# A change to a kernel

A Trainium2 kernel in Tile. Each change is traced through the code before it is run; then its result is given, and at the end why.

## The inputs

From the reference program:

~~~python
D_MODEL = 1024
BATCH = 1
SEQ = 512
DEPTH = 2
GRID_W = 64
CTX_LEN = 256
N_MIXERS = 4
HEAD_DIM = 64
GQA_HEADS = 16
GQA_KV_HEADS = 4
CONV_WIDTH = 31
DIFF_HEADS = 8
DIFF_V_DIM = 2 * HEAD_DIM
SWA_HEADS = 16
SWA_KV_HEADS = 4
WINDOW = 128
Q_BLOCK = 128
D_FF = 4 * D_MODEL
ROPE_THETA = 10000.0
EPS = 1e-6
NEG_INF = -1e30
kernel_name = 'hybrid_interleaved_dit_prefix_trunk'
_drawn_inputs = setup_inputs
def setup_inputs(seed: int = 0) -> dict:
    key = jax.random.key(seed)
    ks = iter(jax.random.split(key, 48))
    D = D_MODEL
    def nrm(shape, scale):
        return jax.random.normal(next(ks), shape, jnp.float32) * scale
    def gain(shape):
        return 1.0 + nrm(shape, 0.02)
    nA, nB, nC, nD = (_n_layers_of(m) for m in range(N_MIXERS))
    gqa_w = (GQA_HEADS + 2 * GQA_KV_HEADS) * HEAD_DIM
    swa_w = (SWA_HEADS + 2 * SWA_KV_HEADS) * HEAD_DIM
    return {
        'x': nrm((BATCH, SEQ, D), 1.0),
        'c': nrm((BATCH, D), 1.0),
        'ctx': nrm((BATCH, CTX_LEN, D), 1.0),
        'c_ctx': nrm((D,), 1.0),
        'norm1_g': gain((DEPTH, D)),
        'norm2_g': gain((DEPTH, D)),
        'mod_w': nrm((DEPTH, D, 6 * D), 0.5 * D ** -0.5),
        'mod_b': nrm((DEPTH, 6 * D), 0.02),
        'mlp_up': nrm((DEPTH, D, D_FF), D ** -0.5),
        'mlp_down': nrm((DEPTH, D_FF, D), D_FF ** -0.5),
        'gqa_w_qkv': nrm((nA, D, gqa_w), D ** -0.5),
        'gqa_q_g': gain((nA, HEAD_DIM)),
        'gqa_k_g': gain((nA, HEAD_DIM)),
        'gqa_w_o': nrm((nA, GQA_HEADS * HEAD_DIM, D), (GQA_HEADS * HEAD_DIM) ** -0.5),
        'conv_w_pw1': nrm((nB, D, 2 * D), D ** -0.5),
        'conv_b_pw1': nrm((nB, 2 * D), 0.02),
        'conv_w_dw': nrm((nB, CONV_WIDTH, D), CONV_WIDTH ** -0.5),
        'conv_b_dw': nrm((nB, D), 0.02),
        'conv_ln_g': gain((nB, D)),
        'conv_ln_b': nrm((nB, D), 0.02),
        'conv_w_pw2': nrm((nB, D, D), D ** -0.5),
        'conv_b_pw2': nrm((nB, D), 0.02),
        'diff_w_qkv': nrm((nC, D, 3 * DIFF_HEADS * DIFF_V_DIM), D ** -0.5),
        'diff_q_g': gain((nC, HEAD_DIM)),
        'diff_k_g': gain((nC, HEAD_DIM)),
        'diff_lam_q1': nrm((nC, HEAD_DIM), 0.1),
        'diff_lam_k1': nrm((nC, HEAD_DIM), 0.1),
        'diff_lam_q2': nrm((nC, HEAD_DIM), 0.1),
        'diff_lam_k2': nrm((nC, HEAD_DIM), 0.1),
        'diff_subln_g': gain((nC, DIFF_V_DIM)),
        'diff_w_o': nrm((nC, DIFF_HEADS * DIFF_V_DIM, D), (DIFF_HEADS * DIFF_V_DIM) ** -0.5),
        'swa_w_qkv': nrm((nD, D, swa_w), D ** -0.5),
        'swa_q_g': gain((nD, HEAD_DIM)),
        'swa_k_g': gain((nD, HEAD_DIM)),
        'swa_sink': nrm((nD, SWA_HEADS), 0.5),
        'swa_w_o': nrm((nD, SWA_HEADS * HEAD_DIM, D), (SWA_HEADS * HEAD_DIM) ** -0.5),
    }
def setup_inputs(seed=0):
    import zlib
    import numpy as np
    out = dict(_drawn_inputs(seed))
    spreads = {}
    factors = {'ctx': 5.129,
     'norm1_g': 8.0,
     'norm2_g': 4.345,
     'gqa_q_g': 8.0,
     'gqa_k_g': 8.0,
     'conv_b_pw1': 64.0,
     'conv_b_dw': 64.0,
     'conv_ln_g': 64.0,
     'conv_ln_b': 64.0,
     'conv_b_pw2': 64.0}
    for name, (base, spread) in spreads.items():
        noise = np.random.default_rng([zlib.crc32(name.encode()), seed]).standard_normal(out[name].shape)
        drawn = base * np.exp(spread * noise) if base else spread * noise
        out[name] = jnp.asarray(drawn.astype(out[name].dtype))
    for name, factor in factors.items():
        out[name] = (out[name] * factor).astype(out[name].dtype)
    return out
~~~

## The kernel

This version passes the check below. Parts that the changes do not touch are left out, as marked.

~~~python
from contextlib import ExitStack
import numpy as np
import concourse.bass as bass
import concourse.tile as tile
from concourse import mybir
from concourse._compat import with_exitstack
F32 = mybir.dt.float32
F32R = mybir.dt.float32r
AF = mybir.ActivationFunctionType
ALU = mybir.AluOpType
AX = mybir.AxisListType
PSUM = bass.MemoryType.PSUM
P = 128
D = 1024
NT = D // P
# ... lines 16 to 319 left out
for _n, _w in PAR:
    POFF[_n] = (_o, _w)
    _o += _w
NPAR = _o
HS = [slice(0, 256), slice(256, 512)]
CST = [("ident", P), ("cos", 4 * 32), ("sin", 4 * 32), ("qg", HD), ("kg", HD), ("i32", 32)]
COFF = {}
_o = 0
for _n, _w in CST:
    COFF[_n] = (_o, _w)
    _o += _w
NCST = _o
@with_exitstack
def trunk(ctx: ExitStack, tc: tile.TileContext, par, cst, xT, cT, modp, modt, wqkv, wo, up, down, pw1, wtoe, pw2, out):
    nc = tc.nc
    pers = ctx.enter_context(tc.tile_pool(name="pers", bufs=1))
    wraw = ctx.enter_context(tc.tile_pool(name="wraw", bufs=2))
    whl = ctx.enter_context(tc.tile_pool(name="whl", bufs=4))
    sm = ctx.enter_context(tc.tile_pool(name="sm", bufs=4))
    tp = ctx.enter_context(tc.tile_pool(name="tp", bufs=1))
    def tmp(n=512, dt=F32):
        return tp.tile([P, n], dt, tag="t", name="t", bufs=6)
    ps = ctx.enter_context(tc.tile_pool(name="ps", bufs=1, space=PSUM))
    rr = [0]
    def mm_bank():
        i = rr[0] % 5
        rr[0] += 1
        if i < 3:
            return ps.tile([P, 512], F32, tag="mm", name="mm", bufs=3)
        return ps.tile([P, 512], F32, tag="pv", name="pv", bufs=2)
    def sn_bank():
        return ps.tile([P, 512], F32, tag="sn", name="sn", bufs=3)
    def ms_bank():
        return ps.tile([P, 512], F32, tag="sn", name="sn", bufs=3)
    par_t = pers.tile([P, NPAR], F32, name="par_t")
    nc.sync.dma_start(par_t, par)
    def pcol(name, i=0, n=1):
        o, _ = POFF[name]
        return par_t[:, o + i:o + i + n]
    cst_t = pers.tile([P, NCST], F32, name="cst_t")
    ident = cst_t[:, 0:P]
    sel = pcol("sel", 0, 2)[0:4]
    ones = pers.tile([P, P], F32, name="ones")
# ... lines 363 to 370 stand in the diff
    sil = pers.tile([P, NT, 2], F32, name="sil")
    sil4 = pers.tile([P, NT * 4 + 96], F32R, name="sil4")
    nc.vector.memset(sil4[:, NT * 4:].bitcast(F32), 0.0)
    s4 = sil4[:, 0:NT * 4].rearrange("p (k q) -> p k q", q=4)
    cc = pcol("cc", 0, 16).rearrange("p (k q) -> p k q", q=2)
    nc.scalar.activation(sil, cc, AF.Exp, scale=-1.0)
    nc.vector.tensor_scalar(out=sil, in0=sil, scalar1=1.0, scalar2=None, op0=ALU.add)
    nc.vector.reciprocal(out=sil, in_=sil)
    nc.vector.tensor_tensor(out=sil, in0=sil, in1=cc, op=ALU.mult)
    nc.scalar.copy(s4[:, :, 0:2], sil)
    nc.vector.tensor_tensor(out=s4[:, :, 2:4], in0=sil, in1=s4[:, :, 0:2].bitcast(F32), op=ALU.subtract)
    hh, hl = [], []
    spare = [pers.tile([P, SEQ], F32, tag=f"{n}{j}", name="m2") for j in range(4, NT) for n in ("hh", "hl")]
    extra = [None, ()]
    def split_parts(raw, pos):
        res = []
        pool = whl
        if extra[0] is not None and pos in extra[1]:
            pool = extra[0]
        def cast(i):
            hi = pool.tile([P, 1024], F32R, tag="whi", name="whi", bufs=4)
            lo = pool.tile([P, 1024], F32R, tag="wlo", name="wlo", bufs=4)
            nc.scalar.copy(hi, raw[:, i * 1024:(i + 1) * 1024])
            res.append((hi, lo))
        def low(i, eng=nc.gpsimd if pos in POOLW else nc.vector):
            hi, lo = res[i]
            eng.tensor_tensor(out=lo, in0=raw[:, i * 1024:(i + 1) * 1024], in1=hi.bitcast(F32), op=ALU.subtract)
        def part(i, *e):
            cast(i)
            low(i, *e)
        def at(o, n):
            hi, lo = res[o // 1024]
            o %= 1024
            return hi[:, o:o + n], lo[:, o:o + n]
        return lambda *e: part(0, *e), lambda *e: part(1, *e), at, {f"{n}{i}": lambda f=f, i=i: f(i) for n, f in (("C", cast), ("L", low)) for i in range(2)}
    def split_pair(raw):
        at = {}
        res = {}
        cuts = ((0, 1024, ("a12", "a11")), (512, 1024, ("s2", "s1")), (0, 512, ("s4",)), (1024, 1024, ("s3", "a22")))
        a12, a11, a21, a22 = (raw[:, i * 512:(i + 1) * 512] for i in range(4))
        def cast(i):
            o, n, names = cuts[i]
            hi = extra[0].tile([P, 1024], F32R, tag="whi", name="whi", bufs=4)
            lo = extra[0].tile([P, 1024], F32R, tag="wlo", name="wlo", bufs=4)
            nc.scalar.copy(hi[:, :n], raw[:, o:o + n])
# ... lines 416 to 418 left out
        def low(i):
            o, n, _ = cuts[i]
            hi, lo = res[i]
            nc.vector.tensor_tensor(out=lo[:, :n], in0=raw[:, o:o + n], in1=hi[:, :n].bitcast(F32), op=ALU.subtract)
        def add(out, a, b, op=ALU.add):
# ... lines 424 to 431 left out
    def split(raw, pos):
        if pos in paired:
            at, steps = split_pair(raw)
# ... lines 435 to 437 left out
        first, second, at, _ = split_parts(raw, pos)
# ... lines 439 to 475 left out
    def w_load():
        raw = wraw.tile([P, 2048], F32, tag="raw", name="raw")
        nc.sync.dma_start(raw, wlist[wpos[0]])
        wpos[0] += 1
        return raw, wpos[0] - 1
# ... lines 481 to 483 left out
    def w_steps():
        if wpos[0] == len(wlist):
            return {}
        raw, pos = w_load()
        if pos in paired:
            at, steps = split_pair(raw)
        else:
            _, _, at, steps = split_parts(raw, pos)
        wready.append(at)
        return steps
    def w_next(ahead=1):
        while len(wready) < 1 + ahead and wpos[0] < len(wlist):
            w_fetch()
        return wready.pop(0)
    def w_prefetch(n):
        while len(wready) < n and wpos[0] < len(wlist):
            w_fetch()
    def rsqrt_small(v, n):
        s = sm.tile([P, 8], F32, tag="s1", name="s1")
        nc.scalar.activation(s[:, :n], v, AF.Ln)
        r0 = sm.tile([P, 8], F32, tag="s2", name="s2")
        nc.scalar.activation(r0[:, :n], s[:, :n], AF.Exp, scale=-0.5)
        t = sm.tile([P, 8], F32, tag="s3", name="s3")
        nc.vector.tensor_tensor(out=t[:, :n], in0=r0[:, :n], in1=r0[:, :n], op=ALU.mult)
        nc.vector.scalar_tensor_tensor(out=t[:, :n], in0=t[:, :n], scalar=-0.5, in1=v, op0=ALU.mult, op1=ALU.mult)
        r = sm.tile([P, 8], F32, tag="s4", name="s4")
        nc.vector.scalar_tensor_tensor(out=r[:, :n], in0=t[:, :n], scalar=1.5, in1=r0[:, :n], op0=ALU.add, op1=ALU.mult)
        return r
    def rstd_bcast(sqs, st, rb):
# ... lines 513 to 518 left out
        v = sm.tile([P, 8], F32, tag="s0", name="s0")
        nc.vector.tensor_scalar(out=v[:, :nt], in0=st[:, :nt], scalar1=EPS, scalar2=None, op0=ALU.add)
        r = rsqrt_small(v[:, :nt], nt)
        dg = tmp()
        nc.vector.tensor_tensor(
            out=dg[:, :nt * P].rearrange("p (t q) -> p t q", t=nt),
            in0=ident.unsqueeze(1).to_broadcast([P, nt, P]),
            in1=r[:, :nt].unsqueeze(2).to_broadcast([P, nt, P]), op=ALU.mult)
        nc.tensor.matmul(rb, lhsT=ones, rhs=dg[:, :nt * P], start=True, stop=True)
    class SqAcc:
# ... lines 529 to 531 left out
        def add(self, src, hf):
            s = tmp(256)
            nc.scalar.activation(s, src, AF.Square)
            if self.t[hf] is None:
                self.t[hf] = pers.tile([P, 256], F32, tag="sqa", name="sqa", bufs=4)
# ... lines 537 to 539 left out
    def norm_half(sq, hf, A, B, full=None):
# ... lines 541 to 543 left out
        rstd_bcast([sq.t[hf]], norm_half.sn[hf][:, 256:258], rb)
        for j in range(NT):
            modulate(x[j][:, HS[hf]], rb, A(j), B(j), hh[j][:, HS[hf]], hl[j][:, HS[hf]], 256)
            if full is not None and hf:
                nc.scalar.activation(full[j][:, HS[hf]], norm_half.t, AF.Identity, bias=B(j))
    fin = [None]
    def pair_gemm(evac, after, ticks=(0, 0, 0)):
        mod_run(ticks[0])
        ws = [w_next(1), w_next(1)]
        accs = [mm_bank() for _ in range(4)]
        for hf in range(2):
            hs = HS[hf]
            for k in range(NT):
                for i in range(4):
                    passes(accs[i][:, hs], *ws[i // 2](k * 256 + i % 2 * P, P), hh[k][:, hs], hl[k][:, hs],
                           k == 0, k == NT - 1)
            if evac is not None:
                for i in range(4):
                    evac(i, hf, accs[i][:, hs])
            mod_run(ticks[1 + hf])
            if after is not None:
                after(hf)
        return accs
    def modulate(src, rb, A, B, hi, lo, n):
        t = tmp()
        norm_half.t = t[:, :n]
        nc.vector.scalar_tensor_tensor(out=t[:, :n], in0=src, scalar=A, in1=rb[:, :n], op0=ALU.mult, op1=ALU.mult)
        nc.scalar.activation(hi, t[:, :n], AF.Identity, bias=B)
        nc.vector.scalar_tensor_tensor(out=lo, in0=t[:, :n], scalar=B, in1=hi.bitcast(F32), op0=ALU.add, op1=ALU.subtract)
    def passes(acc, ahi, alo, bhi, blo, first, last):
        nc.tensor.matmul(acc, lhsT=ahi, rhs=bhi, start=first, stop=False)
        nc.tensor.matmul(acc, lhsT=ahi, rhs=blo, start=False, stop=False)
        nc.tensor.matmul(acc, lhsT=alo, rhs=bhi, start=False, stop=last)
    mcol = pers.tile([P, 12, NT], F32, name="mcol")
    gcol = pers.tile([P, 12, NT], F32, name="gcol")
    modi = {}
    sbc = pers.tile([P, D], F32, name="sbc")
    def mod_slot(l, v):
        return l * 6 + v
    mod_raw = []
    def mod_fetch():
        if len(mod_raw) + mod_pos[0] < len(mod_units):
            idx, b, i = mod_units[mod_pos[0] + len(mod_raw)]
# ... lines 587 to 604 stand in the diff
        if b == 3 and i == 1:
            mod_final(l, v)
    def mod_final(l, v):
        s = mod_slot(l, v)
        mb = pcol("modb", l * 48 + v * 8, 8)
        nc.vector.tensor_tensor(out=mcol[:, s], in0=mcol[:, s], in1=mb, op=ALU.add)
        if v in (1, 4):
            g = pcol("n1g" if v == 1 else "n2g", l * 8, 8)
            nc.vector.scalar_tensor_tensor(out=gcol[:, s], in0=mcol[:, s], scalar=1.0, in1=g, op0=ALU.add, op1=ALU.mult)
# ... lines 614 to 627 stand in the diff
    def acol(l, v, j):
        return gcol[:, mod_slot(l, v), j:j + 1]
    def squares_hi(mp, at, key, r):
        ah = mp.tile([P, SEQ], F32R, tag="ah", name="ah", bufs=8)
        al = mp.tile([P, SEQ], F32R, tag="al", name="al", bufs=8)
        nc.scalar.activation(r, r, AF.Square)
        nc.scalar.copy(ah, r)
        at[key] = (ah, al)
        return ah, al
    def squares_lo(al, r, ah):
        nc.vector.tensor_tensor(out=al, in0=r, in1=ah.bitcast(F32), op=ALU.subtract)
    def squares(mp, at, key, r):
        ah, al = squares_hi(mp, at, key, r)
        squares_lo(al, r, ah)
    def relu2(mp, at, key, acc):
        r = tmp()
        nc.scalar.activation(r, acc, AF.Relu)
        squares(mp, at, key, r)
    def quads(mp, full):
        forms = {n: [mp.tile([P, 4, 256], F32R, name=f"{n}{e}") for e in "hl"] for n in ("t2", "t3", "t4")}
        first, second = HS
        def quad(j):
            b = {}
            for i in (j, j + 4):
                hf = slice(0, SEQ) if full is None else first
                b[i] = tmp() if full is None else full[i]
                nc.vector.tensor_tensor(out=b[i][:, hf], in0=hh[i][:, hf].bitcast(F32),
                                        in1=hl[i][:, hf].bitcast(F32), op=ALU.add)
            b11, b12, b21, b22 = (b[i][:, hs] for i in (j, j + 4) for hs in HS)
            pair = [tmp(), tmp()]
            t1, t2, t3, t4 = (t[:, hs] for t in pair for hs in HS)
            nc.vector.tensor_tensor(out=t1, in0=b11, in1=b12, op=ALU.subtract)
            nc.vector.scalar_tensor_tensor(out=t2, in0=t1, scalar=-1.0, in1=b22, op0=ALU.mult, op1=ALU.subtract)
            nc.vector.tensor_tensor(out=t3, in0=b22, in1=b12, op=ALU.subtract)
            nc.vector.scalar_tensor_tensor(out=t4, in0=t2, scalar=-1.0, in1=b21, op0=ALU.mult, op1=ALU.subtract)
            for n, t in (("t2", t2), ("t3", t3), ("t4", t4)):
                hi, lo = (f[:, j] for f in forms[n])
                nc.scalar.copy(hi, t)
                nc.vector.tensor_tensor(out=lo, in0=t, in1=hi.bitcast(F32), op=ALU.subtract)
        def t1_split():
            for j in range(4):
                b, t1 = tmp(), tmp(256)
                nc.vector.tensor_tensor(out=b, in0=hh[j].bitcast(F32), in1=hl[j].bitcast(F32), op=ALU.add)
                nc.vector.tensor_tensor(out=t1, in0=b[:, first], in1=b[:, second], op=ALU.subtract)
                nc.scalar.copy(hh[j][:, second], t1)
# ... lines 673 to 685 left out
    def mlp(l, v, after):
        final = after is None
        sq = SqAcc(nc.vector)
        first, second = HS
        with tc.tile_pool(name=f"mlp{l}", bufs=1) as mp:
# ... lines 691 to 696 left out
            if l == 0:
                mod_run(8)
# ... lines 699 to 719 left out
            def d_unit(auto=True):
                g, j = downs.pop(0)
                if j % 4 == 0:
                    dw[0] = w_next() if auto else wready.pop(0)
# ... lines 724 to 728 left out
            def up_pair(p):
                w = wready.pop(0)
# ... lines 731 to 740 left out
                def mod():
                    if l == 0:
                        mod_run(1)
# ... lines 744 to 748 left out
                p1u2, p5u3, ca, cb = tmp(), tmp(), tmp(), tmp()
                product(x_, w["a11"], t["b11"], True)
                nc.scalar.copy(p1u2[:, first], x_)
# ... lines 752 to 755 left out
                nc.scalar.copy(p5u3[:, first], y_)
# ... lines 757 to 760 left out
                nc.scalar.copy(p1u2[:, second], x_)
# ... lines 762 to 773 left out
                nc.scalar.copy(p5u3[:, second], x_)
# ... lines 775 to 789 left out
            with tc.manual_schedule(engines={ET.PE}):
                downs += [(0, j) for j in range(NT)]
                for _ in range(4):
                    d_unit()
                    if l == 0:
                        mod_run(1)
                for p in range(3, NCONV[l]):
# ... lines 797 to 799 left out
                    for i in range(4):
                        d_unit()
                        if l == 0:
                            mod_run(1 + (i == 3))
# ... lines 804 to 840 left out
    with ExitStack() as st0:
# ... lines 842 to 854 left out
        ab = pers.tile([P, 4, 2, 2, 2], F32, name="ab")
# ... lines 856 to 864 left out
        eps_t = pers.tile([P, 1], F32, name="eps_t")
        nc.vector.memset(eps_t, EPS)
        sel68 = pers.tile([P, 2], F32R, name="sel68")
        nc.scalar.copy(sel68, pcol("mask2", 0, 2))
        sh4 = pers.tile([P, 4 * 4 + 96], F32R, name="sh4")
# ... lines 870 to 884 left out
        raw0 = wraw.tile([P, 2048], F32, tag="raw", name="raw")
# ... lines 886 to 908 left out
        rcol = pers.tile([P, 8], F32, name="rcol")
        ecol = pers.tile([P, 8], F32, name="ecol")
        for j in range(NT):
            hh.append(pers.tile([P, SEQ], F32R, tag=f"hh{j}", name=f"hh{j}"))
            hl.append(pers.tile([P, SEQ], F32R, tag=f"hl{j}", name=f"hl{j}"))
        engines = {"V": nc.vector, "P": nc.gpsimd}
        tiles, rows, w_hl, tots, msq, lrow, l_r, srow = {}, {}, {}, {}, {}, {}, {}, {}
        def u_tile(name, dt=F32R):
            return ap.tile([P, 512], dt, tag="u", name=name, bufs=NU)
        def mod_hi(b, v, q):
            tiles[b, v, q] = [u_tile("mhi")]
            nc.scalar.copy(tiles[b, v, q][0], mraw0[b][v][q])
        def mod_lo(b, v, q, e):
            lo = u_tile("mlo")
            hi = tiles[b, v, q][0]
            last = engines[e].tensor_tensor(out=lo, in0=mraw0[b][v][q], in1=hi.bitcast(F32), op=ALU.subtract)
            if e == "P":
                tiles["pool"] = last
            tiles[b, v, q].append(lo)
        def mod_mm(b, v, g):
            for q in (2 * g, 2 * g + 1):
                for e in range(2):
                    k = 2 * q + e
                    for i, w in enumerate(tiles[b, v, q]):
                        nc.tensor.matmul(regions[b, v][0:96], lhsT=sil4[:, 4 * k:4 * k + 96], rhs=w[:, e * 256:(e + 1) * 256],
                                         start=k == 0 and i == 0, stop=k == NT - 1 and i == 1)
        def mod_row(b, v):
            rows[b, v] = tmp()[0:4, 0:256]
            nc.scalar.copy(rows[b, v], regions[b, v][0:4])
# ... lines 938 to 942 left out
        def mod_ab(b, v):
            o = 16 + 8 * b + 4 * v
            nc.vector.tensor_tensor(out=ab[:, b, v], in0=col_bank[:, o:o + 4].rearrange("p (i c) -> p i c", c=2),
                                    in1=pcol("b01", 4 * b + 2 * v, 2).unsqueeze(2).to_broadcast([P, 2, 2]), op=ALU.add)
            if v == 0:
                nc.vector.scalar_tensor_tensor(out=ab[:, b, 0], in0=ab[:, b, 0], scalar=1.0,
                                               in1=pcol("n1g", 2 * b, 2).unsqueeze(2).to_broadcast([P, 2, 2]),
# ... lines 950 to 954 left out
        def target(k, j):
            if k == "x":
                return hh[j], hl[j]
            if hc[j] is None:
# ... lines 959 to 969 left out
        def shifted_a(k, j):
            tiles[k, j] = tmp(width[k])
            nc.scalar.activation(tiles[k, j], source(k, j), AF.Identity, scale=coef(0, k, j))
        def shifted_b(k, j):
            nc.vector.scalar_tensor_tensor(out=tiles[k, j], in0=rinv[k], scalar=coef(1, k, j), in1=tiles[k, j],
                                           op0=ALU.mult, op1=ALU.add)
        def shifted_hi(k, j):
            nc.scalar.copy(target(k, j)[0], tiles[k, j])
        def shifted_lo(k, j):
            hi, lo = target(k, j)
            nc.vector.tensor_tensor(out=lo, in0=tiles[k, j], in1=hi.bitcast(F32), op=ALU.subtract)
# ... lines 981 to 983 left out
        def kv_hi(p):
            w_hl[p] = [whl.tile([P, 1024], F32R, tag=tag, name=tag, bufs=4) for tag in ("whi", "wlo")]
            nc.scalar.copy(w_hl[p][0], kv_raw(p))
# ... lines 987 to 995 left out
        def kv_part(b, t):
            if t == len(kv_acc):
                kv_acc.append(pv_bank() if t == 4 else sn_bank())
            for j in (2 * b, 2 * b + 1):
                w1, w2 = kv_w(j)
                h, o = (hc[j], t) if t < 2 else (None, t - 2)
                a, c = (h[:, i, o * P:(o + 1) * P] if h is not None else (hh, hl)[i][j][:, o * P:(o + 1) * P] for i in range(2))
# ... lines 1003 to 1005 left out
        def square(k, i):
            tiles["sq", k, i] = u_tile("tot", F32) if i == 0 else tmp()
            if i == 0:
                tots[k] = tiles["sq", k, i]
            nc.scalar.activation(tiles["sq", k, i], cx2[i] if k == "c" else x0[i], AF.Square)
        def square_add(k, i, e):
            engines[e].tensor_tensor(out=tots[k], in0=tots[k], in1=tiles["sq", k, i], op=ALU.add)
# ... lines 1013 to 1018 left out
        def mean_out(k):
            msq[k] = tmp(width[k])
            nc.scalar.copy(msq[k], rbx if k == "x" else rbc[:, :CTX])
        def rinv_step(k, i):
# ... lines 1023 to 1027 left out
            elif i == 2:
                tiles["rt", k] = tmp(width[k])
                nc.vector.tensor_tensor(out=tiles["rt", k], in0=r, in1=r, op=ALU.mult)
            elif i == 3:
                nc.vector.scalar_tensor_tensor(out=tiles["rt", k], in0=m, scalar=EPS, in1=tiles["rt", k], op0=ALU.add, op1=ALU.mult)
            elif i == 4:
                nc.vector.scalar_tensor_tensor(out=r, in0=tiles["rt", k], scalar=-3.0, in1=r, op0=ALU.add, op1=ALU.mult)
# ... lines 1035 to 1048 left out
        def sh_row(i):
            if i == 2:
                nc.vector.tensor_tensor(out=srow[0][32:36], in0=row_bank[0:4], in1=srow[0][0:4].bitcast(F32), op=ALU.subtract)
            else:
                nc.scalar.copy(srow[0][64 * i:64 * i + 4], row_bank[0:4])
# ... lines 1054 to 1067 left out
            for t in range(NKT):
                nc.tensor.matmul(col_bank[:, 2 * t:2 * t + 2], lhsT=l_r[t], rhs=sel68[0:68], start=True, stop=True)
        def stat_cols():
            v = sm.tile([P, 8], F32, tag="s0", name="s0")
            c = sm.tile([P, 8], F32, tag="s5", name="s5")
            nc.vector.tensor_scalar(out=c[:, :NKT], in0=col_bank[:, 0:2 * NKT].rearrange("p (t q) -> p t q", q=2)[:, :, 0],
                                    scalar1=0.5, scalar2=None, op0=ALU.mult)
            nc.vector.tensor_tensor(out=v[:, :NKT], in0=c[:, :NKT], in1=c[:, :NKT], op=ALU.mult)
            nc.vector.tensor_scalar(out=ecol[:, :NKT], in0=v[:, :NKT], scalar1=EPS, scalar2=None, op0=ALU.mult)
            r = rsqrt_small(v[:, :NKT], NKT)
            nc.vector.tensor_copy(rcol[:, :NKT], r[:, :NKT])
        def kv_shift(t):
            kv_add(t, lhsT=l_r[t], rhs=srow[0][0:68])
        def sil_diag(i):
            tiles["dg", i] = tmp()
            nc.vector.tensor_tensor(out=tiles["dg", i].rearrange("p (k q) -> p k q", k=4), in0=ident.unsqueeze(1).to_broadcast([P, 4, P]),
                                    in1=sil[:, 4 * i:4 * i + 4, 0:1].to_broadcast([P, 4, P]), op=ALU.mult)
        def sil_mm(i):
            tiles["sb", i] = sn_bank()
            nc.tensor.matmul(tiles["sb", i], lhsT=ones, rhs=tiles["dg", i], start=True, stop=True)
        def sil_out(i):
            nc.scalar.copy(sbc[:, i * 512:(i + 1) * 512], tiles["sb", i])
        steps = {f.__name__: f for f in (
            mod_hi, mod_lo, mod_mm, mod_row, mod_cols, mod_ab, scaled_hi, scaled_lo, shifted_a, shifted_b, shifted_hi,
            shifted_lo, kv_hi, kv_lo, kv_part, square, square_add, mean_mm, mean_out, rinv_step, sh_cols, sh_mm, sh_zero,
            sh_row, rinv_hi, rinv_lo, stat_mm, stat_cols, kv_shift, sil_diag, sil_mm, sil_out)}
        ET = mybir.EngineType
        with tc.manual_schedule(engines={ET.PE, ET.Activation, ET.DVE, ET.Pool}):
            for name, *args in START:
                steps[name](*args)
        if STOP:
            return
        tq = ap.tile([P, 4, 2, HD], F32, name="tq")
        tk = ap.tile([P, 4, 2, HD], F32, name="tk")
        for t_, gname in ((tk, "kg"), (tq, "qg")):
            go = COFF[gname][0]
            for ci, cn in enumerate(("cos", "sin")):
                co = COFF[cn][0]
                for hf in range(2):
                    with tc.issue_after(tiles["pool"].ins):
                        nc.gpsimd.tensor_tensor(
                            out=t_[:, :, ci, hf * 32:(hf + 1) * 32],
                            in0=cst_t[:, co:co + 128].rearrange("p (t d) -> p t d", t=4),
                            in1=cst_t[:, go + hf * 32:go + (hf + 1) * 32].unsqueeze(1).to_broadcast([P, 4, 32]),
                            op=ALU.mult)
        kg = cst_t[:, COFF["kg"][0]:COFF["kg"][0] + HD]
        def vview(t):
            return t.rearrange("p t (a b d) -> p t a b d", a=2, b=3)
        vt = ap.tile([P, len(FULL), 6 * HD], F32, tag="vt", name="vt")
        nc.gpsimd.memset(vview(vt)[:, :, :, 1, :], 1.0)
        if SPLIT:
            vh = ap.tile([P, len(SPLIT), 6 * HD], F32R, name="vh")
            vl = ap.tile([P, len(SPLIT), 6 * HD], F32R, name="vl")
            nc.gpsimd.memset(vview(vh)[:, :, :, 1, :].bitcast(F32), 1.0)
            nc.gpsimd.memset(vview(vl)[:, :, :, 1, :].bitcast(F32), 0.0)
        knat = []
        for t in range(NKT // 2):
            kt2 = ap.tile([P, 2, NKV, HD], F32, tag="u", name="knat", bufs=NU)
            knat += [kt2[:, 0], kt2[:, 1]]
        qnat = [ap.tile([P, NH * HD], F32, tag="q4", name="qnat", bufs=4).rearrange("p (h d) -> p h d", d=HD) for t in range(4)]
        k1 = [ap.tile([P, NKEY], F32R, tag="kk", name=f"k1_{i}", bufs=8) for i in range(NKV)]
        k2 = [ap.tile([P, NKEY], F32R, tag="kk", name=f"k2_{i}", bufs=8) for i in range(NKV)]
        def head_rstd(acc, nh, t):
            s = tmp()
            nc.scalar.activation(s[:, :nh * HD], acc[:, :nh * HD], AF.Square)
            ss = sm.tile([P, 8], F32, tag="s0", name="s0")
            nc.vector.tensor_reduce(out=ss[:, :nh], in_=s[:, :nh * HD].rearrange("p (h d) -> p h d", d=HD),
                                    op=ALU.add, axis=AX.X)
            nc.vector.tensor_scalar(out=ss[:, :nh], in0=ss[:, :nh], scalar1=1.0 / HD, scalar2=ecol[:, t:t + 1],
                                    op0=ALU.mult, op1=ALU.add)
            return rsqrt_small(ss[:, :nh], nh)
        def rope(acc, nh, tab, dst):
            n = nh * HD
            raw = tmp()
            nc.scalar.copy(raw[:, :n], acc[:, :n])
            m = []
            for ci, (eng, src) in enumerate(((nc.vector, acc), (nc.gpsimd, raw))):
                t = raw if ci else tmp()
                tv = t[:, :n].rearrange("p (h d) -> p h d", d=HD)
                eng.tensor_tensor(out=tv, in0=src[:, :n].rearrange("p (h d) -> p h d", d=HD),
                                  in1=tab[:, ci].unsqueeze(1).to_broadcast([P, nh, HD]), op=ALU.mult)
                m.append(tv)
            nc.vector.tensor_tensor(out=dst[:, :, 0:32], in0=m[0][:, :, 0:32], in1=m[1][:, :, 32:64], op=ALU.subtract)
            nc.vector.tensor_tensor(out=dst[:, :, 32:64], in0=m[1][:, :, 0:32], in1=m[0][:, :, 32:64], op=ALU.add)
        def scale_heads(dst, r, nh):
            return nc.gpsimd.tensor_tensor(out=dst, in0=dst, in1=r[:, :nh].unsqueeze(2).to_broadcast([P, nh, HD]), op=ALU.mult)
        def qkv_gemm(acc, hi_of, lo_of, ws):
            for half in range(2):
                for kk in range(4):
                    k = half * 4 + kk
                    w1, w2 = ws[half](kk * 512, 512)
                    nc.tensor.matmul(acc, lhsT=hi_of(k), rhs=w1, start=k == 0, stop=False)
                    nc.tensor.matmul(acc, lhsT=hi_of(k), rhs=w2, start=False, stop=False)
                    nc.tensor.matmul(acc, lhsT=lo_of(k), rhs=w1, start=False, stop=k == NT - 1)
        for t in range(NKT):
            acc = kv_acc[t]
            r = head_rstd(acc, NKV, t)
            if t < 2:
                nc.vector.tensor_tensor(out=knat[t], in0=acc[:, :256].rearrange("p (h d) -> p h d", d=HD),
                                        in1=kg.unsqueeze(1).to_broadcast([P, NKV, HD]), op=ALU.mult)
# ... lines 1168 to 1179 left out
        def k_prep():
            for pr in range(2):
                for b in range(2):
                    tps = sn_bank()
                    for t in range(3):
                        nc.tensor.transpose(out=tps[:, t * P:(t + 1) * P],
                                            in_=knat[b * 3 + t][:, 2 * pr:2 * pr + 2, :].rearrange("p h d -> p (h d)"),
                                            identity=ident)
                    ks = slice(b * 384, (b + 1) * 384)
                    for e in range(2):
                        kv = 2 * pr + e
                        src = tps[e * HD:(e + 1) * HD, 0:384]
                        nc.scalar.copy(k1[kv][0:HD, ks], src)
                        nc.scalar.copy(k1[kv][HD:2 * HD, ks], src)
                        nc.vector.tensor_tensor(out=k2[kv][0:HD, ks], in0=src, in1=k1[kv][0:HD, ks].bitcast(F32),
                                                op=ALU.subtract)
            for kv in range(NKV):
                nc.gpsimd.memset(k2[kv][HD:HD + 2].bitcast(F32), 1.0)
        qs = {}
        nmx = {}
        dgs = {}
        qt = {}
        def q_prep(pr):
            tps = ms_bank()
            for tt in range(4):
                nc.tensor.transpose(out=tps[:, tt * P:(tt + 1) * P],
                                    in_=qnat[tt][:, 2 * pr:2 * pr + 2, :].rearrange("p h d -> p (h d)"),
                                    identity=ident)
            qt[pr] = ap.tile([P, SEQ], F32, tag="u", name="qt", bufs=NU)
            nc.scalar.copy(qt[pr], tps)
        def q_copy(pr, e):
            q1 = ap.tile([P, SEQ], F32R, tag="u", name="q1", bufs=NU)
            q2 = ap.tile([P, SEQ], F32R, tag="u", name="q2", bufs=NU)
            src = qt[pr][e * HD:(e + 1) * HD]
            nc.vector.tensor_copy(q2[0:HD], src)
            nc.scalar.copy(q1[0:HD], src)
            nc.vector.tensor_tensor(out=q1[HD:2 * HD], in0=src, in1=q2[0:HD].bitcast(F32), op=ALU.subtract)
            qs[2 * pr + e] = (q1, q2)
        def row_max(h, tt):
            q1, _ = qs[h]
            kv = h // 4
            if tt == 0:
                nmx[h] = sm.tile([P, 4, 2], F32, tag="nm", name="nm")
            for b in range(2):
                sn = sn_bank()
                nc.tensor.matmul(sn[:, :384], lhsT=q1[:, tt * P:(tt + 1) * P], rhs=k1[kv][:, b * 384:(b + 1) * 384],
# ... lines 1226 to 1241 stand in the diff
            for tt in range(4):
                acc = mm_bank()
                qkv_gemm(acc, lambda k: hh[k][:, tt * P:(tt + 1) * P], lambda k: hl[k][:, tt * P:(tt + 1) * P], ws)
                r = head_rstd(acc, 8, tt + 2)
                dst = qnat[tt][:, c * 8:(c + 1) * 8]
                rope(acc, 8, tq[:, tt], dst)
                last_scale = scale_heads(dst, r, 8)
                if (c, tt) == KP:
                    k_prep()
                if (c, tt) == QP:
                    q_prep(0)
                    q_copy(0, 0)
                    q_copy(0, 1)
                for h in range(2):
                    if (c, tt) == RM[h]:
                        for t in range(4):
                            row_max(h, t)
                        max_row(h, max_diag(h))
        def scores(h, t):
            q1, q2 = qs[h]
            kv = h // 4
            s = ps.tile([P, 512], F32, tag="mm", name="mm", bufs=3)
            nc.tensor.matmul(s, lhsT=k1[kv][:, t * P:(t + 1) * P], rhs=q1, start=True, stop=False)
            nc.tensor.matmul(s, lhsT=k2[kv][0:HD + 1, t * P:(t + 1) * P], rhs=q2[0:HD + 1], start=False, stop=True)
            p_ = ap.tile([P, SEQ], F32, tag="u", name="pp", bufs=NU)
            nc.scalar.activation(p_, s, AF.Exp, scale=1.0 / 8.0)
            if t not in SPLIT:
                return p_, None
            hl_ = whl.tile([P, 1024], F32R, tag="whi" if SPLIT.index(t) % 2 else "wlo", name="phl")
            nc.scalar.activation(hl_[:, 0:512], s, AF.Exp, scale=1.0 / 8.0)
            return p_, hl_
        def split_p(p_, hl_):
            if hl_ is not None:
                nc.vector.tensor_tensor(out=hl_[:, 512:1024], in0=p_, in1=hl_[:, 0:512].bitcast(F32), op=ALU.subtract)
        def weigh(h, t, pv, p_, hl_):
            kv = h // 4
            i = (kv // 2 * 3 + kv % 2) * HD
            if hl_ is None:
                f = FULL.index(t)
                nc.tensor.matmul(pv, lhsT=vt[:, f, i:i + P], rhs=p_, start=t == 0, stop=t == NKT - 1)
            else:
                f = SPLIT.index(t)
                passes(pv, vh[:, f, i:i + P], vl[:, f, i:i + P], hl_[:, 0:512], hl_[:, 512:1024], t == 0, t == NKT - 1)
        opair = {}
        tasks = {}
        def later(g, fn):
            tasks.setdefault(g, []).append(fn)
        def finish(g, h, pv):
            qs.pop(h)
            e = h % 2
            if e == 0:
                opair[0] = [ap.tile([P, SEQ], F32, tag="u", name=n, bufs=NU) for n in ("dn", "ou")]
            dn, ou = opair[0]
            oo = h // 4 % 2 * HD
            od = HD - oo
            nc.scalar.copy(dn[e * HD:(e + 1) * HD], pv[od:od + HD])
            nc.scalar.copy(ou[e * HD:(e + 1) * HD], pv[oo:oo + HD])
            if e == 1:
                j = h // 2
                rd = ap.tile([P, SEQ], F32, tag="u", name="rd", bufs=NU)
                def recip():
                    nc.scalar.activation(rd, dn, AF.Ln)
                    nc.scalar.activation(rd, rd, AF.Exp, scale=-1.0)
                def newton():
                    nc.vector.tensor_tensor(out=dn, in0=dn, in1=rd, op=ALU.mult)
                    nc.vector.scalar_tensor_tensor(out=rd, in0=dn, scalar=-2.0, in1=rd, op0=ALU.add, op1=ALU.mult)
                def scale():
                    nc.vector.scalar_tensor_tensor(out=ou, in0=ou, scalar=-1.0, in1=rd, op0=ALU.mult, op1=ALU.mult)
                def hi():
                    nc.scalar.copy(hh[j], ou)
                def lo():
                    fin[0] = nc.vector.tensor_tensor(out=hl[j], in0=ou, in1=hh[j].bitcast(F32), op=ALU.subtract)
# ... lines 1314 to 1320 stand in the diff
            for g in range(NH * NKT + 3):
                h, t = divmod(g, NKT)
                if h < NH:
                    if t == 0:
                        pvs[h] = ps.tile([P, 512], F32, tag="pv", name="pv", bufs=2)
                    pend[g] = scores(h, t)
                if h < NH:
                    split_p(*pend[g])
                if g >= 2 and g - 2 < NH * NKT:
                    wh, wt_ = divmod(g - 2, NKT)
                    weigh(wh, wt_, pvs[wh], *pend.pop(g - 2))
                    if wt_ == NKT - 1:
                        later(g + 1, lambda g=g, wh=wh: finish(g + 1, wh, pvs.pop(wh)))
                ah, ai = divmod(g + 8, NKT)
                if 2 <= ah < NH:
                    if ai < 4:
                        row_max(ah, ai)
                    elif ai == 4:
                        dgs[ah] = max_diag(ah)
                        later(g + 2, lambda ah=ah: max_row(ah, dgs.pop(ah)))
                for lead, fn in ((11, lambda p: q_prep(p)), (10, lambda p: q_copy(p, 0)), (6, lambda p: q_copy(p, 1))):
                    p, m = divmod(g + lead, 12)
                    if m == 0 and 1 <= p < NH // 2:
                        fn(p)
# ... lines 1345 to 1361 stand in the diff
            def evac(i, hf, acc):
                j = half * 4 + i
                hs = HS[hf]
                nc.vector.scalar_tensor_tensor(out=x[j][:, hs], in0=acc, scalar=col(l, v, j), in1=x[j][:, hs],
                                               op0=ALU.mult, op1=ALU.add)
                sq.add(x[j][:, hs], hf)
            pair_gemm(evac, (lambda hf: after(sq, hf)) if half else None, WOT[half] if l == 0 else (0, 0, 0))
    def norm_mlp(l, full):
        return lambda sq, hf: norm_half(sq, hf, lambda j: acol(l, 4, j), lambda j: col(l, 3, j), full)
    def norm_conv(sq, hf):
        norm_half(sq, hf, lambda j: acol(1, 1, j), lambda j: col(1, 0, j))
    xp = ctx.enter_context(tc.tile_pool(name="xp", bufs=1))
    x = [xp.tile([P, SEQ], F32, name=f"x{j}") for j in range(NT)]
    for j in range(NT):
        nc.sync.dma_start(x[j], xT[:, j])
    rr[0] += 2
    mlp(0, 2, norm_conv)
    mod_run(80)
    with ExitStack() as st1:
        cp = st1.enter_context(tc.tile_pool(name="cp", bufs=1))
        act_set("sigmoid_and_others")
        gb = sm.tile([P, 8], F32, tag="gb", name="gb", bufs=1)
        nc.vector.tensor_tensor(out=gb, in0=mcol[:, mod_slot(1, 2)], in1=pcol("bpw2", 0, 8), op=ALU.mult)
        wt = cp.tile([P, NGRP, NBLK * NPH], F32, name="wt")
        nc.sync.dma_start(wt, wtoe)
        z = []
        us, ugs = [], []
        zsum = cp.tile([P, SEQ], F32, name="zsum")
        cb = cp.tile([P, SEQ], F32, name="cb")
        qs = cp.tile([P, SEQ], F32, name="qs")
        ds_ = cp.tile([P, SEQ], F32, name="ds_")
        inv_h = cp.tile([P, P], F32, name="inv_h")
        nc.gpsimd.memset(inv_h, 2.0 / D)
        i32 = cst_t[:, COFF["i32"][0]:COFF["i32"][0] + 32]
        def end_taps(j, dst):
            src = ugs[j].rearrange("p (s i) -> p s i", s=NPH)
            dst = dst.rearrange("p (s i) -> p s i", s=NPH)
            for n, (k, d, sh) in enumerate(ALL_ENDS if j in SHORT else ENDS):
                so = slice(max(0, -d), NPH - max(0, d))
                si = slice(so.start + d, so.stop + d)
                io = slice(max(0, -sh), P - max(0, sh))
                ii = slice(io.start + sh, io.stop + sh)
                nc.vector.scalar_tensor_tensor(out=dst[:, so, io], in0=src[:, si, ii], scalar=pcol("wend", j * len(ALL_ENDS) + n),
                                               in1=dst[:, so, io], op0=ALU.mult, op1=ALU.add)
        def conv(j):
# ... lines 1407 to 1418 left out
            for gq in range(4):
                tz = cp.tile([P, NBLK, P], F32, tag="tz", name="tz", bufs=5)
                b0 = 1 if j in SHORT else 0
                nc.vector.tensor_tensor(
                    out=tz[:, b0:].rearrange("p b (s c) -> p (b s) c", s=NPH),
                    in0=i32.unsqueeze(1).to_broadcast([P, (NBLK - b0) * NPH, 32]),
                    in1=wt[:, j * 4 + gq, b0 * NPH:].unsqueeze(2).to_broadcast([P, (NBLK - b0) * NPH, 32]), op=ALU.mult)
# ... lines 1426 to 1440 left out
            if off is None:
                end_taps(j, zj)
            if j < 4:
# ... lines 1444 to 1447 left out
                if j == 3:
                    m = ms_bank()
                    nc.tensor.matmul(m, lhsT=inv_h, rhs=zsum, start=True, stop=True)
                    nc.scalar.copy(cb, m)
# ... lines 1452 to 1456 left out
        def center(j, hf, off=None):
            hs = HS[hf]
            if off is None:
# ... lines 1460 to 1463 left out
            s = tmp(256)
# ... lines 1465 to 1471 left out
        for j in range(NT):
# ... lines 1473 to 1482 left out
            sg = tmp()
# ... lines 1484 to 1490 left out
            for gq in range(4):
                for s in range(NPH):
                    dst, src = u[s * 32:(s + 1) * 32, gq, 4:P + 4], ug[gq * 32:(gq + 1) * 32, s * P:(s + 1) * P]
                    if gq < SHUF:
                        nc.scalar.copy(dst, src)
# ... lines 1496 to 1505 left out
        for hf in range(2):
# ... lines 1507 to 1509 left out
            m2 = tmp(256)
# ... lines 1511 to 1518 left out
        for hf in range(2):
            hs = HS[hf]
            var, r0 = rs[hf]
            t = tmp(256)
# ... lines 1523 to 1525 left out
            for j in range(NT):
# ... lines 1527 to 1529 left out
                v = tmp(256)
                nc.scalar.activation(v, n, AF.Silu, bias=pcol("lnb", j), scale=pcol("lng", j))
                nc.scalar.copy(hh[j][:, hs], v)
# ... lines 1533 to 1535 left out
def _layout(inp):
# ... lines 1537 to 1544 left out
    cc = np.stack([a["c"].reshape(NT, P), a["c_ctx"].reshape(NT, P)], axis=2)
# ... lines 1546 to 1568 left out
    ang = np.concatenate([row[:, None] * inv, col[:, None] * inv], axis=-1).astype(f)
# ... lines 1570 to 1583 left out
    modp = np.ascontiguousarray(np.stack([sc, sh], axis=1).reshape(8, P, 2048))
# ... lines 1585 to 1632 left out
~~~

## The check

Each version is built for the chip and then run in the instruction-level simulator with its race detector on. The run must end, and the outputs must be finite and agree with the reference within bounds. A version can fail by a data race, a semaphore race, a deadlock, NaN or inf, wrong values, a read of memory that it has not written, or a refusal by the build. The simulator fills memory that was never written with NaN and refuses most reads of bytes that still belong to an earlier tile. Tile gives a tile its slot at its first write; tiles of one tag take their slots in the order in which the code first writes them, while other ready work may be reordered; a deadlock over slots is found when the kernel is built.

## Change 1, to the kernel above

~~~diff
--- before.py
+++ after.py
@@ -363,8 +363,8 @@
     nc.vector.memset(ones, 1.0)
     inv_d = pers.tile([P, P], F32, name="inv_d")
     nc.vector.memset(inv_d, 1.0 / D)
-    ones_r = pers.tile([P, P], F32R, name="ones_r")
-    nc.scalar.copy(ones_r, ones)
+    ident_r = pers.tile([P, P], F32R, name="ident_r")
+    nc.scalar.copy(ident_r, ident)
     def act_set(name):
         tc.keep_in_program_order(nc.scalar.preload_act_table_set(name))
     act_set("natural_log_exp_and_others")
@@ -587,18 +587,9 @@
             raw = wraw.tile([P, 1024], F32, tag="mraw", name="mraw", bufs=2)
             nc.sync.dma_start(raw, modt[idx, b, :, i * 1024:(i + 1) * 1024])
             mod_raw.append(raw)
-    def mod_unit(raw, idx, b, i, pool):
+    def mod_unit(raw, idx, b, i):
         l, v = MODV[idx]
         s = mod_slot(l, v)
-        if pool is not None:
-            n = 1024
-            nc.gpsimd.tensor_tensor(out=raw, in0=raw, in1=sbc, op=ALU.mult)
-            while n > 32:
-                n //= 2
-                nc.gpsimd.tensor_tensor(out=raw[:, :n], in0=raw[:, :n], in1=raw[:, n:2 * n], op=ALU.add)
-            o = idx * 128 + (2 * b + i) * 16
-            nc.gpsimd.tensor_tensor(out=pool[:, o:o + 16], in0=raw[:, :16], in1=raw[:, 16:32], op=ALU.add)
-            return
         nc.vector.scalar_tensor_tensor(
             out=tmp(1024, mybir.dt.bfloat16), in0=raw, scalar=1.0, in1=sbc, op0=ALU.mult, op1=ALU.mult,
             accum_out=mcol[:, s, 2 * b + i:2 * b + i + 1])
@@ -614,14 +605,14 @@
     MODV = [(0, 2), (0, 3), (0, 4), (0, 5)] + [(1, v) for v in range(6)]
     mod_units = [(i, b, h) for i in range(10) for b in range(4) for h in range(2)]
     mod_pos = [0]
-    def mod_run(k, pool=None):
+    def mod_run(k):
         for _ in range(k):
             if mod_pos[0] < len(mod_units):
                 while len(mod_raw) < 2 and len(mod_raw) + mod_pos[0] < len(mod_units):
                     mod_fetch()
                 u = mod_units[mod_pos[0]]
                 mod_pos[0] += 1
-                mod_unit(mod_raw.pop(0), *u, pool)
+                mod_unit(mod_raw.pop(0), *u)
                 mod_fetch()
     def col(l, v, j):
         return mcol[:, mod_slot(l, v), j:j + 1]
@@ -1226,16 +1217,14 @@
                                  start=True, stop=True)
                 nc.vector.tensor_reduce(out=nmx[h][:, tt, b:b + 1], in_=sn[:, :384], op=ALU.max, axis=AX.X)
         def max_diag(h):
-            nm = sm.tile([P, 4], F32, tag="nn", name="nn")
+            nm = sm.tile([P, 4], F32R, tag="nn", name="nn")
             nc.vector.tensor_reduce(out=nm, in_=nmx.pop(h), op=ALU.max, axis=AX.X, negate=True)
-            dg = tmp(512, F32R)
-            nc.vector.tensor_tensor(
-                out=dg.rearrange("p (t q) -> p t q", t=4), in0=ident.unsqueeze(1).to_broadcast([P, 4, P]),
-                in1=nm.unsqueeze(2).to_broadcast([P, 4, P]), op=ALU.mult)
-            return dg
-        def max_row(h, dg):
+            return nm
+        def max_row(h, nm):
             mb = ms_bank()
-            nc.tensor.matmul(mb, lhsT=ones_r, rhs=dg, start=True, stop=True)
+            for tt in range(4):
+                nc.tensor.matmul(mb[:, tt * P:(tt + 1) * P], lhsT=nm[:, tt:tt + 1].to_broadcast([P, P]), rhs=ident_r,
+                                 start=True, stop=True)
             nc.scalar.copy(qs[h][1][HD:HD + 1], mb[HD:HD + 1])
         for c in range(2):
             ws = [w_next(), w_next(1 - c)]
@@ -1314,7 +1303,6 @@
                 last = h == NH - 1
                 for k, fn in enumerate((recip, newton, scale, hi, lo)):
                     later(g if last else g + 1 + k, fn)
-        mparts = tmp(384)
         pend = {}
         pvs = {}
         with tc.manual_schedule(engines={mybir.EngineType.PE, mybir.EngineType.Activation, mybir.EngineType.DVE}):
@@ -1345,17 +1333,9 @@
                 while tasks.get(g):
                     tasks[g].pop(0)()
                 if t == 2 and h < NH:
-                    with tc.issue_after(last_scale.ins):
-                        mod_run(2 if h % 4 == 0 and h < 12 else 1 if h < 13 else 0, mparts)
+                    mod_run(2 if h % 4 == 0 and h < 12 else 1 if h < 13 else 0)
                 if g == NH * NKT - 12:
                     w_prefetch(1)
-        with tc.issue_after(fin[0].ins):
-            for i in range(2):
-                l, v = MODV[i]
-                nc.vector.tensor_reduce(out=mcol[:, mod_slot(l, v)],
-                                        in_=mparts[:, i * 128:(i + 1) * 128].rearrange("p (n q) -> p n q", q=16),
-                                        op=ALU.add, axis=AX.X)
-                mod_final(l, v)
     def proj_residual(l, v, after):
         sq = SqAcc(nc.vector)
         for half in range(2):
~~~

### Trace

**Step 1. The hunks.**
- Hunk 1 replaces `ones_r` with `ident_r`, a [P, P] F32R tile of `pers` (the same 512 bytes per partition). It is filled by `nc.scalar.copy(ident_r, ident)`, where `ident = cst_t[:, 0:P]`.
- Hunk 2 drops the gpsimd branch of `mod_unit` and its `pool` argument.
- Hunk 3 drops `pool` from `mod_run`.
- Hunk 4 makes `nm` (pool `sm`, tag "nn") F32R. It removes the `dg` tile (tag "t") and replaces one N=512 matmul with four N=128 matmuls into one "sn" bank, with a broadcast `lhsT`.
- Hunk 5 removes `mparts`, a "t" tile.
- Hunk 6 calls `mod_run` without `issue_after`. It also removes the final reductions over `mparts` and the two explicit `mod_final` calls.

**Step 2. Hunk 1: who writes `ident` before it is read?** The old line read `ones`, which `nc.vector.memset(ones, 1.0)` writes a few lines earlier. The new line reads `cst_t[:, 0:128]`. The lines up to this point, in order, are:
- `par_t = pers.tile(...)`
- `nc.sync.dma_start(par_t, par)`
- `def pcol`
- `cst_t = pers.tile([P, NCST], F32, name="cst_t")`
- `ident = cst_t[:, 0:P]`
- `sel = pcol("sel", 0, 2)[0:4]`
- `ones = pers.tile(...)`
- `nc.vector.memset(ones, 1.0)`
- the `inv_d` tile and its memset
- the `ident_r` tile and the copy

`par_t` is followed by its DMA, but `cst_t` is not. Could a write hide in a gap? Counting the printed lines from 320 (`for _n, _w in PAR:`) puts `def trunk` at 333, `par_t` at 354, its DMA at 355, `cst_t` at 359, `ident` at 360, `sel` at 361 and `ones` at 362. The hunk then begins at 363. The numbering is complete, so no line is omitted between the creation of `cst_t` and the copy.

The parameter `cst` appears in no printed DMA. Its load must therefore stand in a left-out range, and every such range inside `trunk` comes after line 370. The first reads of `cst_t` in the old program were in helpers run from `START`, such as `sil_diag`, and in the `tq`/`tk` products. A late load was enough for those.

**Step 3. Can Tile move the load in front of the copy?** Dependencies are recorded as instructions are traced, from the access history of the tile. At the copy, `cst_t` has no earlier writer, so no read-after-write edge exists. The later DMA writes bytes that an earlier instruction read, which is a write-after-read edge, so the DMA is held behind the copy. Reordering of ready work cannot cross that edge. A tile also receives its slot only at its first write, so at the copy `cst_t` has no written contents on any schedule. The suspicion holds: the ACT copy reads memory that was never written.

**Step 4. How far would the value travel?** If the read were let through, `ident_r` would hold NaN. Each `max_row` matmul multiplies by it, and `nc.scalar.copy(qs[h][1][HD:HD + 1], mb[HD:HD + 1])` puts the result in row HD of `q2`. `scores` uses that row in every exponential. A NaN is thus the later consequence, and the unwritten read is met first, near the first instructions on ScalarE.

**Step 5. Hunks 2, 3 and 6: is the modulation complete?** The calls per head are 2 for h = 0, 4, 8, then 1 for the other ten heads below 13, then 0. That gives 6 + 10 = 16 units. With 8 units per `MODV` entry, entries 0 and 1 are finished, as before. The last unit of each has b=3, i=1, and `if b == 3 and i == 1: mod_final(l, v)` now runs inside `mod_unit`. The removed tail also called `mod_final`, so each entry is still finalised once. The DVE instruction sums 1024 products into `mcol[:, s, 2*b+i]`, one column for each of the 8 units. `sbc` comes from `sil_out` in `START`. No printed caller still passes `pool`.

**Step 6. Slots of tag "t".** `mod_unit` takes a bf16 [P, 1024] tile, 2048 bytes, the same as a [P, 512] F32 tile. Its only writer is the DVE instruction itself and nothing reads it, so it frees at once. `mparts` and `dg` no longer hold slots, so pressure on the six slots falls. `mraw` has two buffers, each with one DVE reader, and the refill by `mod_fetch` follows that reader. No cycle appears here.

**Step 7. Hunk 4: the arithmetic.** With `lhsT[k, m] = nm[k, tt]` for all m and `rhs` the identity, out[m, n] = sum over k of nm[k, tt] * I[k, n] = nm[n, tt]. That is the row which the old `ones` times `dg` product gave. Columns 0-127 up to 384-511 are written by tt = 0 to 3, within one 2 KiB bank. Each matmul has `start=True`, which clears the bank's written bits but not its data. Since no group accumulates afterwards, the Trainium skill's page "PSUM — Partial Sum Buffer" makes this harmless. Both operands are F32R. The old `dg` was rounded to F32R too, so the precision is alike.

**Step 8. Hunk 4: legality and lifetime.** `nm[:, tt:tt+1].to_broadcast([P, P])` has a zero element step along the partition, and dim 0 still steps one row. The Trainium skill does not say that a stationary operand may not repeat an element. A max reduction into F32R loses nothing by accumulation, though a builder check on it cannot be seen here. `nm` is 16 bytes as before, with four buffers. One is written per head and released after `max_row` two trips later, so at most one or two are live.

**Step 9. Weighing.** The modulation move, the slots and the row construction hold. The copy in hunk 1 stands before any write of `cst_t` on every schedule, and dependency tracking puts the load after it. The forecast is a read of never-written memory at `nc.scalar.copy(ident_r, ident)`. A NaN reported downstream is the second possibility, and a refusal over an operand is less likely.

Verdict before the run: it reads memory that it has not written, or goes out of bounds (chance of passing: 4 in 100).

### Result

The version read memory that it had not written, or went out of bounds.

~~~text
RuntimeError: Attempt to read data for sbuf tensor cst_t_75 (id: 7) accessed memory that's uninitialized
~~~

## Trying a fix

Steps 2 and 3 found this: `cst_t` in the message (`cst_t_75`, id 7) is the tile that `nc.scalar.copy(ident_r, ident)` reads before any write is traced. The copy must follow the load; after `START`, whose `sil_diag` already reads `ident`, it does, and `max_row` comes later.

~~~diff
--- before.py
+++ after.py
@@ -365,5 +365,4 @@
     nc.vector.memset(inv_d, 1.0 / D)
     ident_r = pers.tile([P, P], F32R, name="ident_r")
-    nc.scalar.copy(ident_r, ident)
     def act_set(name):
         tc.keep_in_program_order(nc.scalar.preload_act_table_set(name))
@@ -1089,4 +1088,5 @@
         if STOP:
             return
+        nc.scalar.copy(ident_r, ident)
         tq = ap.tile([P, 4, 2, HD], F32, name="tq")
         tk = ap.tile([P, 4, 2, HD], F32, name="tk")
~~~

The copy now has the load of `cst_t` as its earlier writer, and every `max_row` reads `ident_r` after it. The tile keeps its 512 bytes per partition in `pers`. The late first write of a tile with its own tag should cause no slot wait. The first stop may have hidden a fault in the broadcast F32R `lhsT` or in the sixteen modulation units on DVE; neither shows one by reading. Chance of passing: 85 in 100.

The patched version passed the check.

The pass confirms that `ident_r` is filled after `cst_t` is loaded, within the simulator; the patched version was not run on a chip. The patch cures the fault, keeps all of the change and gives up only the early place of the copy. That the load stands before the copy was inferred: neither it nor the entries of `START` are printed. No run tested the broadcast `lhsT` or the moved modulation units alone.

## Why change 1 failed

The deciding rule, that never-written memory may as a rule not be read, comes from the check. That dependencies follow traced accesses is Tile's rule, so a load traced later cannot serve an earlier copy. The passing kernel copied `ones`, which its memset had already written.

A chip would be harmed too (not run): `ident_r` would take stale SBUF bytes, and `max_row` would put wrong values in row `HD` of `q2`, which feeds the scores.

The trace in hindsight. The forecast was right, by the true cause. Steps 2 and 3 decided it, and they hold. The recount agrees: 3 heads with 2 units and 10 with 1 make 16, and `nm` takes 16 bytes. Step 2 rested on left-out lines in placing the load of `cst` later and in naming the earliest old readers; the message confirms that no write had come before the read. Step 8 left open the broadcast `lhsT` and the reduction into F32R. The patched version keeps both and passes, which settles them for the build and the simulator, not for the chip.

To carry over. When a change adds or moves an instruction that reads a view of another tile, find the write (a DMA, a memset or any other instruction) that fills the bytes it reads and check that it is traced before the read; creating the tile and naming a slice of it write nothing.
